# A change to a kernel

A Trainium2 kernel in Tile. Each change is traced through the code before it is run; then its result is given, and at the end why.

## The inputs

From the reference program:

~~~python
D_MODEL = 1024
BATCH = 1
SEQ = 512
DEPTH = 1
HEAD_DIM = 64
D_MIX = D_MODEL
NSA_WIDTH = D_MIX // 2
NSA_HEADS = NSA_WIDTH // HEAD_DIM
NSA_KV_HEADS = 2
NSA_GQA = NSA_HEADS // NSA_KV_HEADS
KV_WIDTH = NSA_KV_HEADS * HEAD_DIM
CMP_BLOCK = 32
CMP_STRIDE = 16
CMP_HIDDEN = 2 * HEAD_DIM
SEL_BLOCK = 64
SEL_TOPK = 16
WINDOW = 512
Q_BLOCK = 64
N_BRANCH = 3
RWKV_WIDTH = D_MIX - NSA_WIDTH
RWKV_HEADS = RWKV_WIDTH // HEAD_DIM
DECAY_LORA = 64
AAA_LORA = 64
GATE_LORA = 128
D_FF = 4 * D_MODEL
RMS_EPS = 1e-6
GN_EPS = HEAD_DIM * 1e-5
NEG_BIG = -1e30
FORCED_SCORE = 1e6
NSA_SIZES = (NSA_WIDTH,) + (KV_WIDTH,) * 6 + (NSA_HEADS * N_BRANCH,)
RWKV_SIZES = (RWKV_WIDTH,) * 3 + (DECAY_LORA, AAA_LORA, GATE_LORA)
NSA_COLS = sum(NSA_SIZES)
RWKV_COLS = sum(RWKV_SIZES)
D_IN_PROJ = NSA_COLS + RWKV_COLS
kernel_name = 'hybrid_nsa_rwkv7_layer'
_first_inputs = setup_inputs
_narrow_inputs = setup_inputs
~~~

The reference program's inputs, by name, type and shape:

~~~text
x: float32 [1, 512, 1024]
ln_mix_g: float32 [1, 1024]
w_in: float32 [1, 1024, 3096]
nsa_gate_b: float32 [1, 24]
q_norm_g: float32 [1, 64]
kc_norm_g: float32 [1, 64]
ks_norm_g: float32 [1, 64]
kw_norm_g: float32 [1, 64]
cmp_k_pos: float32 [1, 32, 64]
cmp_k_w1: float32 [1, 2048, 128]
cmp_k_w2: float32 [1, 128, 64]
cmp_v_pos: float32 [1, 32, 64]
cmp_v_w1: float32 [1, 2048, 128]
cmp_v_w2: float32 [1, 128, 64]
rwkv_mu: float32 [1, 1792]
rwkv_w0: float32 [1, 512]
rwkv_w2: float32 [1, 64, 512]
rwkv_a0: float32 [1, 512]
rwkv_a2: float32 [1, 64, 512]
rwkv_g2: float32 [1, 128, 512]
rwkv_k_k: float32 [1, 512]
rwkv_k_a: float32 [1, 512]
rwkv_r_k: float32 [1, 8, 64]
rwkv_lnx_w: float32 [1, 512]
rwkv_lnx_b: float32 [1, 512]
w_out: float32 [1, 1024, 1024]
ln_ffn_g: float32 [1, 1024]
w_ff1: float32 [1, 1024, 4096]
w_ff2: float32 [1, 4096, 1024]
~~~

## The kernel

This version passes the check below. Parts that the changes do not touch are left out, as marked.

~~~python
import math
from contextlib import ExitStack
import numpy as np
import concourse.bass as bass
import concourse.tile as tile
from concourse import mybir
from concourse._compat import with_exitstack
F32 = mybir.dt.float32
F32R = mybir.dt.float32r
I32 = mybir.dt.int32
AF = mybir.ActivationFunctionType
ALU = mybir.AluOpType
AX = mybir.AxisListType
T = 512
AHEAD = 4
SCA = [(0, b) for b in range(2)]
SCG = [(h, b) for h in range(2, 4) for b in range(2)]
PRI = (1, 2, 2.2, 2.1)
D = 1024
NT = 4
ZG = 0
YLO = ['c', 'c', 'yy', 'yy']
ORD = ['v0', 'v1', 'cmp', 'kv0', 'kv1', 'q0', 'q1']
PIN = 6
FPP = lambda i, g, n: False
WOG = lambda b, k: b == 0
GATE = [('attn', 3, 1)]
WOC = ('sc', 3, 0)
PRW = (6.5, 6.6, 6.7, 4)
OPO = [(i, b) for b in range(2) for i in range(NT)]
PD = 3
SCP, SCD = 0.85, 0.0
DEEP = 1
YA, YB = (0.45, 0.5), (0.43, 0.4)
LS, FV = 4, 12
UNITS = [(i, g) for g in range(2) for i in range(NT)]
KD = 8
NSA = 1304
RW0 = 1304
DFF = 4096
DECAY = math.exp(-0.5)
BIG = 1e33
PLACES = {
    'wr': (2144, 2), 'wh': (2144, 3), 'wl': (2144, 3), 'n8': (8192, 4), 'c': (2048, 6),
    'zk': (2048, 4), 'zr': (2048, 4), 'zv': (2048, 4), 'e': (2080, 5),
    'ar': (2048, 4), 'uv': (2048, 4), 'ga': (2048, 2), 'yl': (2048, 8), 'qu': (2048, 1), 'lv': (2048, 1),
    'bk': (4096, 1), 'inv': (1024, 6), 'sn': (1024, 1), 'yy': (2048, 2), 'o': (2048, 1),
    'kt': (2048, 8), 'vh': (2048, 4), 'qq': (2048, 7), 'tb': (2048, 1), 'cs': (1024, 4),
}
C_ID = 0
C_GM = 128
C_TRI = 256
C_LM = 384
C_EYE = 544
C_IND = 576
C_BS = 578
C_HM = 706
C_N1 = 708
C_DIST = 0
C_CD = 512
C_CV = 640
C_SLQ = 641
C_SLM = 649
C_N2 = 657
def make_consts():
    c = np.zeros((128, C_N1), np.float32)
    c2 = np.zeros((128, C_N2), np.float32)
    p = np.arange(128)
    s = p % 64
    c[:, C_ID:C_ID + 128] = np.eye(128)
    t64 = np.arange(64)
    c[:, C_GM:C_GM + 64] = s[:, None] < t64[None]
    c[:, C_GM + 64:C_GM + 128] = s[:, None] <= t64[None]
    c[:, C_TRI:C_TRI + 128] = (p[:, None] <= p[None]) & (p[:, None] // 64 == p[None] // 64)
    s32 = p % 32
    t32 = np.arange(32)
    for l in range(5):
        m = 1 << l
        c[:, C_LM + 32 * l:C_LM + 32 * l + 32] = ((t32[None] // m) % 2 == 1) & (s32[:, None] // m == t32[None] // m - 1)
    c[:, C_HM:C_HM + 2] = (p[:, None] // 32) % 2 == np.arange(2)[None]
    c[:, C_EYE:C_EYE + 32] = s32[:, None] == t32[None]
    d = p[:, None] - np.arange(512)[None] + 384
    c2[:, C_DIST:C_DIST + 512] = np.where(d >= 0, d, BIG)
    for i in range(4):
        dc = 128 * i + p[:, None] - 16 * t32[None] - 31
        c2[:, C_CD + 32 * i:C_CD + 32 * i + 32] = np.where((dc >= 0) & (t32[None] < 31), dc, BIG)
    c2[:, C_CV] = p >= 31
    c[:, C_IND:C_IND + 2] = p[:, None] // 64 == np.arange(2)[None]
    c[:, C_BS:C_BS + 128] = p[:, None] // 64 == p[None] // 64
    c2[:, C_SLQ:C_SLQ + 8] = 2.0 ** np.arange(1, 9)
    c2[:, C_SLM:C_SLM + 8] = 2.0 ** -np.arange(1, 9)
    return np.concatenate([c, c2], axis=1)
@with_exitstack
def layer(ctx: ExitStack, tc: tile.TileContext, A, cst, out, dbg=None):
    nc = tc.nc
    PSUM = bass.MemoryType.PSUM
    V, S, G, PE = nc.vector, nc.scalar, nc.gpsimd, nc.tensor
    def dump(name, ap):
        if dbg and name in dbg:
            nc.sync.dma_start(dbg[name], ap)
    def bc(ap, shape):
        return ap.to_broadcast(shape)
    clock = [0.0]
    done = {}
    def merge(streams):
        live = [[pr, n, g_, clock[0], None] for n, (pr, g_) in enumerate(streams)]
        while live:
            for s_ in live:
                if s_[4] is not None and s_[4]():
                    s_[4] = None
                    s_[3] = max(s_[3], clock[0])
            can = [s_ for s_ in live if s_[4] is None]
            assert can, [s_[0] for s_ in live]
            ready = [s_ for s_ in can if s_[3] <= clock[0]]
# ... lines 115 to 118 left out
            try:
                r_ = next(s_[2])
            except StopIteration:
                r_ = None
            if r_ is None:
                live.remove(s_)
                continue
            if callable(r_):
                s_[4] = r_
            else:
                clock[0] += r_[0]
                s_[3] = clock[0] + r_[1]
    cp = ctx.enter_context(tc.tile_pool(name="cp", bufs=1))
    sm = ctx.enter_context(tc.tile_pool(name="sm", bufs=2))
    up = ctx.enter_context(tc.tile_pool(name="up", bufs=1))
    psA = ctx.enter_context(tc.tile_pool(name="psA", bufs=1, space=PSUM))
    def bank(tag, n):
        return lambda shape, name, dt=F32: psA.tile(shape, dt, name=name, tag=tag, bufs=n)
    ps, pi_, pq_, pz_ = bank("ps", 1), bank("pi", 1), bank("pq", 1), bank("pz", 1)
    pa_, pb_ = bank("pa", 2), bank("pb", 2)
    def at(place, shape, name, dt=F32):
        size, n = PLACES[place]
        assert int(np.prod(shape[1:])) * 4 <= size
        return up.tile(shape, dt, name=name, tag=place, bufs=n)
    def cycle(*places):
        k = [0]
        def f(shape, name, dt=F32):
            k[0] += 1
            return at(places[(k[0] - 1) % len(places)], shape, name, dt)
        return f
    def small(n, name):
        return sm.tile([128, n], F32, name=name, tag=name, bufs=1 if n == 32 else 2)
    X = [[at('kt', [128, 512], "x") for _ in range(2)] for _ in range(NT)]
    def load_x(i):
        for b in range(2):
            nc.sync.dma_start(X[i][b], A['x'][0, i * 128:(i + 1) * 128, b * 512:(b + 1) * 512])
    for i in range(2):
        load_x(i)
    CT = cp.tile([128, C_N1], F32, name="CT")
    MH = cp.tile([128, 32], F32, name="MH")
    G.memset(MH, -0.5)
    MO = cp.tile([128, 4], F32, name="MO")
    G.memset(MO, -1.0)
    nc.sync.dma_start(CT[:, 0:C_GM], cst[:, 0:C_GM])
    ident = CT[:, C_ID:C_ID + 128]
    GM = CT[:, C_GM:C_GM + 128]
    TRI = CT[:, C_TRI:C_TRI + 128]
    IND = CT[:, C_IND:C_IND + 2]
    def gain_load(src, place):
        g_ = [at(place[b], [128, 512], "gain") for b in range(2)]
        for b in range(2):
            nc.sync.dma_start(g_[b], src[0:1, b * 512:(b + 1) * 512].partition_broadcast(128))
        return g_
    g1 = gain_load(A['ln_mix_g'], ('vh', 'vh'))
    for i in range(2, NT):
        load_x(i)
    w_in = A['w_in'][0].rearrange("(k p) n -> p k n", p=128)
    first = []
    for h in range(2):
        first.append(at('wr', [128, 2, 256], "wraw"))
        nc.sync.dma_start(first[h], w_in[:, 2 * h:2 * h + 2, RW0 + 6 * 256:RW0 + 7 * 256])
    later = []
    def load(dst, src):
        later.append((dst, src))
    def load_some(n):
        for _ in range(min(n, len(later))):
            nc.sync.dma_start(*later.pop(0))
    NV = 70
    vrow = at('vh', [NV, 128], "vrow")
    o = 0
    VO = {}
    def vload(key, src, rows):
        nonlocal o
        VO[key] = o
        load(vrow[o:o + rows, :], src)
        o += rows
    def vload_perm(key, src):
        nonlocal o
        VO[key] = o
        for p in range(2):
            load(
                vrow[o + 2 * p:o + 2 * p + 2, :].rearrange("e (f d) -> e f d", f=2),
                src[p * 256:(p + 1) * 256].rearrange("(f e d) -> e f d", f=2, e=2))
        o += 4
    load(CT[:, C_GM:C_N1], cst[:, C_GM:C_N1])
    mu = A['rwkv_mu'][0]
    vload('mu', mu[0:1024].rearrange("(k p) -> k p", p=128), 8)
    vload_perm('mu8', mu[1024:1536])
    vload('mu12', mu[1536:1792].rearrange("(k p) -> k p", p=128), 2)
    for key, nm in (('kk', 'rwkv_k_k'), ('ka', 'rwkv_k_a')):
        vload(key, A[nm][0].rearrange("(k p) -> k p", p=128), 4)
# ... lines 210 to 212 left out
    vload('pk', A['cmp_k_pos'][0].rearrange("(a e) d -> a (e d)", e=2), 16)
    vload('pv', A['cmp_v_pos'][0].rearrange("(a e) d -> a (e d)", e=2), 16)
    nv = o
    VEC = cp.tile([128, nv], F32, name="VEC")
    OMU = cp.tile([128, 14], F32, name="OMU")
    KAH = cp.tile([128, 4], F32, name="KAH")
    KAC = cp.tile([128, 4], F32, name="KAC")
    def vec(key, j=0, n=1):
        return VEC[:, VO[key] + j:VO[key] + j + n]
    def feature_vectors():
        pvec = ps([128, nv], "pvec")
        PE.transpose(pvec, vrow[0:nv, :], ident[0:nv, 0:nv])
        V.tensor_copy(VEC, pvec)
        V.tensor_scalar(OMU, vec('mu', 0, 14), -1.0, 1.0, op0=ALU.mult, op1=ALU.add)
        V.tensor_scalar(KAH, vec('ka', 0, 4), 0.5, None, op0=ALU.mult)
        V.tensor_scalar(KAC, vec('ka', 0, 4), -0.5, 1.0, op0=ALU.mult, op1=ALU.add)
    def rsqrt(v, n, key, p=128):
        y = small(n, "rs_y" + key)[0:p]
        G.tensor_tensor(y, v, MH[0:p, 0:n], op=ALU.pow)
        return y
    w_raw, w_hi, w_lo = cycle('wr'), cycle('wh'), cycle('wl')
    def split(raw, shape, hi=None, lo=None, eng=V):
        hi = (hi or w_hi)(shape, "whi", F32R)
        lo = (lo or w_lo)(shape, "wlo", F32R)
        S.copy(hi, raw)
        eng.tensor_tensor(lo, raw, hi.bitcast(F32), op=ALU.subtract)
        return hi, lo
    def wload(src, a, b, perm=False, hi=None, lo=None):
        if first:
            raw = first.pop(0)
        else:
            raw = w_raw([128, a, b], "wraw")
            nc.sync.dma_start(raw, src)
        if not perm:
            return split(raw, [128, a, b], hi, lo)
        hi = w_hi([128, a, b], "whi", F32R)
        lo = w_lo([128, a, b], "wlo", F32R)
        for k in range(a):
            r_ = raw[:, k].rearrange("p (f e d) -> p e f d", f=2, e=2)
            h_ = hi[:, k].rearrange("p (e f d) -> p e f d", f=2, e=2)
            S.copy(h_, r_)
            V.tensor_tensor(lo[:, k].rearrange("p (e f d) -> p e f d", f=2, e=2), r_, h_.bitcast(F32),
                            op=ALU.subtract)
        return hi, lo
    def mm3(o_, l, r, first, last):
        PE.matmul(o_, l[0], r[0], start=first, stop=False)
        PE.matmul(o_, l[0], r[1], start=False, stop=False)
        PE.matmul(o_, l[1], r[0], start=False, stop=last)
    def norm_T(i, x_, gain, NH_, NL_, place, pool, raw=None):
        ss = small(2, "ss")
        tmp = [at(place, [128, 512], "nt") for _ in range(2)]
        for b in range(2):
            S.activation(tmp[b], x_[b], AF.Square, scale=1.0 / 32, accum_out=ss[:, b:b + 1])
        vv = small(1, "vv")
        V.scalar_tensor_tensor(vv, ss[:, 0:1], 1e-6, ss[:, 1:2], op0=ALU.add, op1=ALU.add)
        rs = rsqrt(vv, 1, 'n')
        for b in range(2):
            V.scalar_tensor_tensor(tmp[b], x_[b], rs, gain[b], op0=ALU.mult, op1=ALU.mult)
            pt = pool([128, 4, 128], "pt")
            for kk in range(4):
                PE.transpose(pt[:, kk, :], tmp[b][:, kk * 128:(kk + 1) * 128], ident)
            S.copy(NH_[b][:, i], pt)
            if raw:
                S.copy(raw[b], pt)
            V.tensor_tensor(NL_[b][:, i], pt, NH_[b][:, i].bitcast(F32), op=ALU.subtract)
    XH = [at('n8', [128, NT, 4, 128], "XH", F32R) for _ in range(2)]
    XL = [at('n8', [128, NT, 4, 128], "XL", F32R) for _ in range(2)]
    for i in range(NT):
        norm_T(i, X[i], g1, XH, XL, 'qq', pa_)
    def xk(k, i0=0, i1=NT):
        return XH[k // 4][:, i0:i1, k % 4, :], XL[k // 4][:, i0:i1, k % 4, :]
    def xt(k, i):
        return XH[k // 4][:, i, k % 4, :], XL[k // 4][:, i, k % 4, :]
    t4 = lambda ap: ap.rearrange("p (i t) -> p i t", t=128)
    SG = at('c', [128, T], "SG")
    THA = at('c', [128, T], "THA")
    XA = at('c', [128, T], "XA")
# ... lines 290 to 292 left out
    SEL = THA[96:104, :].rearrange("p (a b) -> p a b", b=64)
    RST = XA[96:104, :].rearrange("p (i t) -> p i t", i=NT)
    load(W2A[0:64, :], A['rwkv_w2'][0])
    load(W2A[64:65, :], A['rwkv_w0'][0:1, :])
    load(A2A[0:64, :], A['rwkv_a2'][0])
    load(A2A[64:65, :], A['rwkv_a0'][0:1, :])
    for p in range(2):
        for e in range(2):
            load(
                G2P[:, 2 * p + e, :].rearrange("r (f d) -> r f d", f=2),
                A['rwkv_g2'][0][:, p * 256:(p + 1) * 256].rearrange("r (f e d) -> r e f d", f=2, e=2)[:, e])
    G.tensor_copy(SEL, bc(ident[96:104, 96:104].unsqueeze(2), [8, 8, 64]))
    Z = {}
    sh_at = cycle('yy', 'yy', 'o')
    def shift_mix(pa, m, outs):
        tmp = sh_at([128, T], "sh")
        G.memset(tmp[:, 0:1], 0.0)
        S.activation(tmp[:, 1:T], pa[:, 0:T - 1], AF.Copy, scale=vec('mu', m))
        n = T // len(outs)
        for i, o_ in enumerate(outs):
            V.scalar_tensor_tensor(o_, pa[:, i * n:(i + 1) * n], OMU[:, m:m + 1], tmp[:, i * n:(i + 1) * n],
                                   op0=ALU.mult, op1=ALU.add)
    COLS = {'cmp': (512, 256, False), 'kv0': (768, 268, False), 'kv1': (1036, 268, False),
            'q0': (0, 256, False), 'q1': (256, 256, False)}
    COLS.update({f'v{b}': (RW0 + 1024 + 256 * b, 256, True) for b in range(2)})
    BLOCKS = [(RW0 + 6 * 256, 256, False), (RW0 + 512, 256, False), (RW0 + 768, 256, False), (RW0, 256, False),
              (RW0 + 256, 256, False)] + [COLS[n] for n in ORD]
    def turn_of(n):
        k = ORD.index(n)
        return lambda: ('in', ORD[k - 1]) in done if k else 'rw_kr' in done
    PIECES = [(c0, n, perm, h) for c0, n, perm in BLOCKS for h in range(4)]
    ahead = []
    turn = [0]
    pos_ = [0]
    def piece(c0, h):
        while len(ahead) < 3 and pos_[0] < len(PIECES):
            c_, n, perm, h_ = PIECES[pos_[0]]
            first = pos_[0] < 4
            ahead.append((c_, h_, wload(w_in[:, 2 * h_:2 * h_ + 2, c_:c_ + n], 2, n, perm,
                                        cycle('zv') if first else None, cycle('zr') if first else None)))
            pos_[0] += 1
        c_, h_, w_ = ahead.pop(0)
        assert (c_, h_) == (c0, h)
        return w_
    def feat_cols(c0, use, halves=False):
        turn[0] ^= 1
        pas = [(pa_, pb_)[turn[0]]([128, T], "pa") for _ in range(2)]
        W = []
        for a in range(2 if halves else 1):
            i0, i1 = (2 * a, 2 * a + 2) if halves else (0, NT)
            for h in range(4):
                if a == 0:
                    W.append(piece(c0, h))
                hi, lo = W[h]
                for kk in range(2):
                    k = 2 * h + kk
                    for j in range(2):
                        js = slice(j * 128, (j + 1) * 128)
                        mm3(t4(pas[j])[:, i0:i1], (hi[:, kk, js], lo[:, kk, js]), xk(k, i0, i1), k == 0, k == KD - 1)
                    yield 1.3 * (i1 - i0) / NT, 0.0
        for j in range(2):
            use(j, pas[j])
    def zt(kind):
        Z[kind] = [at('z' + kind, [128, 4, 128], kind) for _ in range(NT)]
    def rw_in():
        WA = at('e', [128, T], "WA")
        for n, y_ in enumerate(feat_cols(RW0 + 6 * 256, lambda j, pa: shift_mix(pa, 12 + j, [WA if j == 0 else SG]),
                                         halves=True)):
            load_some(LS)
            if n == FV:
                feature_vectors()
            yield y_
        S.activation(THA[0:64, :], WA[0:64, :], AF.Tanh)
        S.copy(XA[0:64, :], WA[64:128, :])
        G.memset(THA[64:65, :], 1.0)
        G.memset(XA[64:65, :], 1.0)
        S.activation(SG, SG, AF.Tanh, scale=0.5)
        V.tensor_scalar(SG, SG, 0.5, 0.5, op0=ALU.mult, op1=ALU.add)
        pss = ps([128, NT, 8], "pss")
        def use_k(f, pa):
            shift_mix(pa, 4 + f, [z_[:, f, :] for z_ in Z['k']])
            sq = at('e', [128, NT, 128], "sq")
            for i in range(NT):
                S.activation(sq[:, i, :], Z['k'][i][:, f, :], AF.Square, scale=vec('kk', f))
            for i in range(NT):
                PE.matmul(pss[:, i, 2 * f:2 * f + 2], sq[:, i, :], IND, start=True, stop=True)
        zt('k')
        for b in range(2):
            yield from feat_cols(RW0 + (2 + b) * 256, lambda j, pa: use_k(2 * b + j, pa))
        yield 0.0, 0.0
        vss = small(32, "vss")
# ... lines 384 to 394 left out
    def rw_v():
        zt('v')
        for b in range(2):
            yield turn_of(f'v{b}')
            yield from feat_cols(COLS[f'v{b}'][0],
                                 lambda j, pa: shift_mix(pa, 8 + 2 * b + j, [z_[:, 2 * b + j, :] for z_ in Z['v']]))
            done['in', f'v{b}'] = 1
        done['rw_in'] = 1
    cv = lambda ap, c: ap[:, :, c * 64:(c + 1) * 64]
    c8 = lambda ap: ap.rearrange("p f (c t) -> p (f c) t", c=2)
    ROW = (slice(0, 64), slice(64, 128))
    ST = {}
    state = {'S': None}
    YR = [None] * NT
    def rw_prep(i):
# ... lines 410 to 412 left out
        ZR, ZK = Z['r'][i], Z['k'][i]
# ... lines 414 to 416 left out
        S.activation(u1, pu, AF.Tanh, scale=0.5)
        V.tensor_scalar(u1, u1, 1.0, None, op0=ALU.add)
# ... lines 419 to 422 left out
        PP = at('e', [128, 8, 65], "PP")
        IP = at('e', [128, 8, 64], "IP")
        DC = sm.tile([128, 8], F32, name="DC", tag="DC")
        G.memset(PP[:, :, 0:1], 1.0)
        S.activation(PP[:, :, 1:65], c8(pc), AF.Exp, scale=-0.5 * DECAY)
        S.activation(IP, c8(pc), AF.Exp, scale=0.5 * DECAY)
# ... lines 429 to 433 left out
        S.activation(ta, pa, AF.Tanh, scale=0.5)
# ... lines 435 to 443 left out
        G.tensor_tensor(ZK, ZK, mk, op=ALU.mult)
        BK = at('bk', [128, 8, 2, 64], "BK")
        ba = at('e', [128, 4, 128], "ba")
        V.scalar_tensor_tensor(ba, ta, 1.0, kkn, op0=ALU.add, op1=ALU.mult)
# ... lines 448 to 452 left out
        AR = [at('ar', [128, 4, 2, 64], "AR") for _ in range(2)]
# ... lines 454 to 459 left out
        GA = [at('ga', [128, 8, 64], f"GA{e}") for e in range(2)]
        YL = [[at('yl', [128, 4, 2, 64], f"YL{e}") for c in range(2)] for e in range(2)]
# ... lines 462 to 483 left out
    def rw_vals(i):
        yield lambda: ('pg', i) in done and 'rw_in' in done and (i < 2 or ('chain', i - 2) in done)
        st = ST[i]
        ZR, ZK, ZV = Z['r'][i], Z['k'][i], Z['v'][i]
        pv = ps([128, 2, 2, 128], "pv")
# ... lines 489 to 493 left out
        UV = [at('uv', [128, 8, 64], f"UV{e}") for e in range(2)]
# ... lines 495 to 505 left out
        V.tensor_tensor(ZV, pbn, ZV, op=ALU.mult)
# ... lines 507 to 510 left out
        GA = st['GA']
        for b_ in range(8):
            for e in range(2):
                PE.matmul(pl[ROW[e], b_, :], GA[e][ROW[1 - e], b_, :], UV[e][ROW[1 - e], b_, :], start=True, stop=True)
        LV = at('lv', [128, 8, 64], "LV")
# ... lines 516 to 519 left out
    def rw_inv(i):
        yield lambda: ('pg', i) in done and (i < 1 or ('inv', i - 1) in done)
        st = ST[i]
        GA = st['GA']
        QL = at('inv', [128, 8, 32], "QL")
        for g in range(4):
            rows = slice(32 * g, 32 * g + 32)
            f_ = V.tensor_copy if g % 2 else S.copy
            f_(QL[rows], GA[g // 2][rows, :, 32 * (g % 2):32 * (g % 2) + 32])
        QU = at('qu', [128, 8, 64], "QU")
        for e in range(2):
            r0 = slice(64 * e, 64 * e + 32)
            (V.tensor_copy if e else S.copy)(QU[r0, :, 32:64], GA[e][r0, :, 32:64])
        done['ql', i] = 1
        def qm(l):
            t_ = at('inv', [128, 8, 32], "qm")
            (G if l else V).tensor_tensor(t_, QL, bc(CT[:, None, C_LM + 32 * l:C_LM + 32 * l + 32], [128, 8, 32]), op=ALU.mult)
            return t_
        Q = at('inv', [128, 8, 32], "Q")
        V.tensor_tensor(Q, qm(0), bc(CT[:, None, C_EYE:C_EYE + 32], [128, 8, 32]), op=ALU.add)
        def tr(q):
            t_ = at('inv', [128, 8, 32], "Tn")
            V.transpose(t_.rearrange("p a b -> p (a b)"), q.rearrange("p a b -> p (a b)"))
            return t_
        Tm = tr(Q)
        def mm32(o_, l, r):
            for b_ in range(8):
                for g in range(4):
                    rows = slice(32 * g, 32 * g + 32)
                    PE.matmul(o_[rows, b_, :], l[rows, b_, :], r[rows, b_, :], start=True, stop=True)
        for l in range(1, 5):
            pz = pi_([128, 8, 32], "pz")
            mm32(pz, qm(l), Tm)
            Zt = at('inv', [128, 8, 32], "Z")
            S.copy(Zt, pz)
            yield 0.9, 0.9
            pd = pi_([128, 8, 32], "pd")
            mm32(pd, Q, Zt)
            Tn = at('inv', [128, 8, 32], "Tn")
            V.tensor_tensor(Tn, Tm, pd, op=ALU.add)
            Tm = Tn
            Q = tr(Tm)
            yield 0.9, 1.4
        pz = pi_([128, 8, 32], "pz")
        for b_ in range(8):
            for e in range(2):
                r0, r1 = slice(64 * e, 64 * e + 32), slice(64 * e + 32, 64 * e + 64)
                PE.matmul(pz[r1, b_, :], QU[r0, b_, 32:64], Tm[r0, b_, :], start=True, stop=True)
        Zt = at('inv', [128, 8, 32], "Z")
        for e in range(2):
            r1 = slice(64 * e + 32, 64 * e + 64)
            S.copy(Zt[r1], pz[r1])
        yield 0.5, 0.9
        px = pi_([128, 8, 32], "px")
        for b_ in range(8):
            for e in range(2):
                r0, r1 = slice(64 * e, 64 * e + 32), slice(64 * e + 32, 64 * e + 64)
# ... lines 577 to 586 left out
    def rw_chain(q):
        i, c = divmod(q, 2)
        st = ST[i]
        cs = slice(4 * c, 4 * c + 4)
        S_ = state['S']
        AR, UV, YL, QU, LV, DC = (st[k] for k in ('AR', 'UV', 'YL', 'QU', 'LV', 'DC'))
        if c == 0:
            st['YY'] = at('yy', [128, 8, 64], "YY")
        YY = st['YY']
# ... lines 596 to 610 left out
        py = pq_([128, 2, 4, 64], "py")
# ... lines 612 to 628 left out
    def rw_out(i):
        st = ST[i]
        YY = st['YY']
        mean = small(8, "mean")
        V.tensor_reduce(mean, YY, axis=AX.X, op=ALU.add)
        V.tensor_scalar(mean, mean, 1.0 / 64, None, op0=ALU.mult)
        V.tensor_tensor(YY, YY, bc(mean.unsqueeze(2), [128, 8, 64]), op=ALU.subtract)
        sq = at('o', [128, 8, 64], "sqy")
        S.activation(sq, YY, AF.Square)
        var = small(8, "var")
        V.tensor_reduce(var, sq, axis=AX.X, op=ALU.add)
        V.tensor_scalar(var, var, 1.0 / 64, 64e-5, op0=ALU.mult, op1=ALU.add)
        rs = rsqrt(var, 8, 'o')
        V.tensor_tensor(YY, YY, bc(rs.unsqueeze(2), [128, 8, 64]), op=ALU.mult)
        yield 0.0, 5.0
        pt = ps([128, 2, 2, 2, 64], "pty")
        for c in range(2):
            for p in range(2):
                PE.transpose(pt[:, c, p].rearrange("p a b -> p (a b)"),
                             YY[:, 4 * c + 2 * p:4 * c + 2 * p + 2, :].rearrange("p a b -> p (a b)"), ident)
        Y1 = at('o', [128, 4, 128], "Y1")
        for p in range(2):
            for e in range(2):
                S.activation(Y1[:, 2 * p + e, :].rearrange("p (c t) -> p c t", c=2), pt[:, :, p, 1 - e, :],
                             AF.Identity, bias=vec('lnb', 2 * p + e), scale=vec('lnw', 2 * p + e))
        G.tensor_tensor(Y1, Y1, st['ZV'], op=ALU.add)
        pgt = ps([128, 4, 128], "pgt")
        for kt in range(4):
            PE.matmul(pgt[:, kt, :], G2P[:, kt, :], SG[:, i * 128:(i + 1) * 128], start=True, stop=True)
        YR[i] = at('zk', [128, 4, 128], "YR")
        V.tensor_tensor(YR[i], Y1, pgt, op=ALU.mult)
        dump(f'YR{i}', YR[i])
        done['out', i] = 1
        yield 1.3, 0.0
    def rw_scan():
        for i in range(NT):
            yield lambda: ('inv', i) in done and ('vals', i) in done
            yield from rw_chain(2 * i)
            yield from rw_chain(2 * i + 1)
            done['chain', i] = 1
    def rw_outs():
        for i in range(NT):
            yield lambda: ('chain', i) in done
            yield from rw_out(i)
    CT2 = cp.tile([128, C_N2], F32, name="CT2")
    load(CT2, cst[:, C_N1:C_N1 + C_N2])
    identr = cp.tile([128, 128], F32R, name="identr")
    DIST = CT2[:, C_DIST:C_DIST + 512]
    GK = cp.tile([128, 3, 64], F32, name="GK")
    GB = cp.tile([128, 24], F32, name="GB")
    GT = cp.tile([128, NT, 24], F32, name="GT")
    KCT = cp.tile([128, 2, 32], F32, name="KCT")
    VCM = cp.tile([128, 2, 4, 64], F32, name="VCM")
    KT, VH, QT = {}, {}, {}
    YN = [None] * NT
    def nsa_consts():
        gq = at('cs', [128, 4, 64], "gq")
        for j, nm in enumerate(('q_norm_g', 'ks_norm_g', 'kw_norm_g', 'kc_norm_g')):
            nc.sync.dma_start(gq[:, j, :], A[nm][0:1, :].partition_broadcast(128))
        for j in range(3):
            V.scalar_tensor_tensor(GK[:, j, :], gq[:, 0, :], -0.125, gq[:, 1 + j, :], op0=ALU.mult, op1=ALU.mult)
        nc.sync.dma_start(GB, A['nsa_gate_b'][0:1, :].partition_broadcast(128))
        V.tensor_copy(identr, ident)
    def tok_cols(c0, n, use):
        pas = [(pa_ if i < 2 else pb_)([128, 512], "pa") for i in range(NT)]
        for h in range(4):
            hi, lo = piece(c0, h)
            for kk in range(2):
                k = 2 * h + kk
                for i in range(NT):
                    mm3(pas[i][:, 0:n], xt(k, i), (hi[:, kk, :], lo[:, kk, :]), k == 0, k == KD - 1)
                    if i % 2:
                        yield 0.7, 0.0
        for i in range(NT):
            use(i, pas[i][:, 0:n])
    def compress(kind, ckv):
        w1 = [at('kt', [128, 4, 128], "cw1") for _ in range(4)]
        w1v = A[('cmp_k_w1', 'cmp_v_w1')[kind]][0].rearrange("(a p) h -> p a h", p=128)
        for a_ in range(4):
            nc.sync.dma_start(w1[a_], w1v[:, 4 * a_:4 * a_ + 4])
        w2 = at('cs', [128, 64], "cw2")
        nc.sync.dma_start(w2, A[('cmp_k_w2', 'cmp_v_w2')[kind]][0])
        XP = []
        for a in range(2):
            pos = vec('pk' if kind == 0 else 'pv', 8 * a, 8)
            xp = at('qq', [128, 8, 2, 31], "XP")
            for kv in range(2):
# ... lines 716 to 728 left out
        V.tensor_scalar(t1, t1, 0.044715, 1.0, op0=ALU.mult, op1=ALU.add)
        V.tensor_tensor(t1, t1, ph, op=ALU.mult)
        S.activation(t1, t1, AF.Tanh, scale=math.sqrt(2.0 / math.pi))
        V.scalar_tensor_tensor(gl, t1, 1.0, ph, op0=ALU.add, op1=ALU.mult)
# ... lines 733 to 738 left out
        yield 0.2, 1.0
        pc_ = pz_([32, 2, 64], "pc_")
        for kv in range(2):
            PE.matmul(pc_[:, kv, :], gt[:, kv, :], w2, start=True, stop=True)
        cm = at('cs', [32, 2, 64], "cm")
        S.activation(cm, pc_, AF.Copy, scale=0.5)
        yield 0.5, 5.0
        if kind == 0:
            sq = at('cs', [32, 2, 64], "cms")
            S.activation(sq, cm, AF.Square)
            s2 = small(2, "s2")
            V.tensor_reduce(s2[0:32], sq, axis=AX.X, op=ALU.add)
            V.tensor_scalar(s2[0:32], s2[0:32], 1.0 / 64, 1e-6, op0=ALU.mult, op1=ALU.add)
            r2 = rsqrt(s2[0:32], 2, 'c', p=32)
            V.tensor_tensor(cm, cm, bc(r2.unsqueeze(2), [32, 2, 64]), op=ALU.mult)
            cd = at('cs', [32, 2, 2, 64], "cd")
            for h in range(2):
                V.tensor_tensor(cd[:, :, h, :], cm, bc(GK[0:32, None, 2, :], [32, 2, 64]), op=ALU.mult)
            pkt = pz_([128, 2, 32], "pkt")
            for kv in range(2):
                PE.transpose(pkt[:, kv, :], cd[:, kv].rearrange("p a b -> p (a b)"), ident[0:32, 0:32])
            S.copy(KCT, pkt)
        else:
            G.memset(VCM, 0.0)
            for h in range(4):
                G.tensor_copy(VCM[32 * h:32 * h + 32, :, h, :], cm)
        done['cmp', kind] = 1
    def compress_both(ckv):
        for kind in range(2):
            yield from compress(kind, ckv[kind])
    def keys(b, kb):
        yield lambda: ('xp', 1) in done
        sq = at('qq', [128, NT * 2, 64], "sqk")
        k8 = kb.rearrange("p i k d -> p (i k) d")
        S.activation(sq, k8, AF.Square)
        s8 = small(8, "s8")
        V.tensor_reduce(s8, sq, axis=AX.X, op=ALU.add)
        V.tensor_scalar(s8, s8, 1.0 / 64, 1e-6, op0=ALU.mult, op1=ALU.add)
        r8 = rsqrt(s8, 8, 'kk')
        V.tensor_tensor(k8, k8, bc(r8.unsqueeze(2), [128, 8, 64]), op=ALU.mult)
        V.tensor_tensor(k8, k8, bc(GK[:, None, b, :], [128, 8, 64]), op=ALU.mult)
        KD = [[at('qq', [128, 4, 2, 64], "KD", F32R) for _ in range(2)] for _ in range(2)]
        for a in range(2):
            src = bc(k8[:, 4 * a:4 * a + 4].unsqueeze(2), [128, 4, 2, 64])
            S.copy(KD[0][a], src)
            V.tensor_tensor(KD[1][a], src, KD[0][a].bitcast(F32), op=ALU.subtract)
        yield 0.0, 7.0
        for hl in range(2):
            for kv in range(2):
                pk_ = pz_([128, 4, 128], "pk_", F32R)
# ... lines 789 to 794 left out
    def queries(g, QR):
# ... lines 796 to 810 left out
        for i in range(NT):
            QD = at('wr', [128, 4, 2, 64], "QD", F32R)
# ... lines 813 to 822 left out
    def nsa_in():
# ... lines 824 to 826 left out
        def cmp_in(j, pa):
            for kv in range(2):
                S.copy(ckv[j][kv][0:64, :], pa[ROW[kv], :])
                V.tensor_copy(ckv[j][kv][64:128, 0:T - 1], pa[ROW[kv], 1:T])
# ... lines 831 to 854 left out
        for b in range(2):
# ... lines 856 to 858 left out
            if b == 0:
                more.append((5, keys(0, kb[0])))
        more.append((5, keys(1, kb[1])))
        g_ = GT.rearrange("p i c -> p (i c)")
        S.activation(g_, g_, AF.Tanh, scale=0.5)
        V.tensor_scalar(g_, g_, 0.5, 0.5, op0=ALU.mult, op1=ALU.add)
        gts0 = GT[:, 0].rearrange("p (h b) -> p b h", b=3)
        V.tensor_scalar(gts0[:, 0], gts0[:, 0], CT2[:, C_CV:C_CV + 1], None, op0=ALU.mult)
        done['gates'] = 1
        for g in range(2):
            yield turn_of(f'q{g}')
            QR = [at('qq', [128, 2, 256], "QR") for _ in range(2)]
            yield from tok_cols(256 * g, 256, lambda i, pa: S.copy(QR[i // 2][:, i % 2], pa))
            done['in', f'q{g}'] = 1
            more.append((5, queries(g, QR)))
        done['nsa_in'] = 1
    AT = {}
    def gate_over(z, g_):
        if ZG:
            G.tensor_tensor(z, z, MO[:, 0:4], op=ALU.pow)
        else:
            V.reciprocal(z, z)
        (G if ZG else V).tensor_tensor(z, z, g_, op=ALU.mult)
    def attns(f_):
        for i, g in UNITS:
            yield from f_(i, g)
    def attn_scores(i, g):
        yield lambda: (UNITS.index((i, g)) < 2 or ('attn',) + UNITS[UNITS.index((i, g)) - 2] in done) and all(k in done for k in ('gates', ('cmp', 0), ('cmp', 1), ('keys', 0), ('keys', 1), ('q', i, g)))
        w = (i + 1) * 128
        hb = max(1, 512 // w) if w != 384 else 1
# ... lines 889 to 891 left out
        for h in range(4):
            PE.matmul(pcs[:, h, :], Qt[:, h, :].bitcast(F32), KCT[:, g, :], start=True, stop=True)
        pc = at('cs', [128, 4, 32], "pcm")
        mnc = small(4, "mnc")
        zc = small(4, "zc")
        for h in range(4):
            V.tensor_tensor_reduce(out=pc[:, h], in0=pcs[:, h], in1=CT2[:, C_CD + 32 * i:C_CD + 32 * i + 32],
                                   scale=2.0 ** -(4 * g + h + 1), scalar=3e38,
                                   op0=ALU.add, op1=ALU.min, accum_out=mnc[:, h:h + 1])
            S.activation(pc[:, h], pc[:, h], AF.Exp, bias=mnc[:, h:h + 1], scale=-1.0, accum_out=zc[:, h:h + 1])
        gate_over(zc, gts[:, 0])
        V.tensor_tensor(pc, pc, bc(zc.unsqueeze(2), [128, 4, 32]), op=ALU.mult)
        yield 0.9, 0.0
        P = []
        for br in range(2):
            P_ = at('n8', [128, 4, 512], "P")
            mn = small(4, "mn")
            z = small(4, "z")
            for h0 in range(0, 4, hb):
                sc = pa_([128, hb, w], "sc")
                for h in range(h0, h0 + hb):
                    for hl in range(2):
                        PE.matmul(sc[:, h - h0, :], Qt[:, h, :],
                                  KT[br, g, hl].rearrange("p i t -> p (i t)")[:, 0:w], start=hl == 0, stop=hl == 1)
                for h in range(h0, h0 + hb):
                    p_ = P_[:, h, 0:w]
                    V.tensor_tensor_reduce(out=p_, in0=sc[:, h - h0, :], in1=DIST[:, 512 - w:512],
                                           scale=2.0 ** -(4 * g + h + 1), scalar=3e38,
                                           op0=ALU.add, op1=ALU.min, accum_out=mn[:, h:h + 1])
                    S.activation(p_, p_, AF.Exp, bias=mn[:, h:h + 1], scale=-1.0, accum_out=z[:, h:h + 1])
                yield SCP * hb * w / 512, SCD * hb * w / 512
            gate_over(z, gts[:, 1 + br])
            for h in range(4):
                if (h, br) in SCA:
                    S.activation(P_[:, h, 0:w], P_[:, h, 0:w], AF.Copy, scale=z[:, h:h + 1])
                else:
                    (G if (h, br) in SCG else V).tensor_scalar(P_[:, h, 0:w], P_[:, h, 0:w], z[:, h:h + 1], None, op0=ALU.mult)
            P.append(P_)
        pct = pb_([128, 128], "pct")
        PE.transpose(pct, pc.rearrange("p h n -> p (h n)"), ident)
        pcT = at('cs', [128, 128], "pcT")
        S.copy(pcT, pct)
        AT[i, g] = P, pcT
        yield 0.9, 0.0
        done['sc', i, g] = 1
    def attn_values(i, g):
        yield lambda: ('sc', i, g) in done
        yield 0.0, 2.0
        P, pcT = AT[i, g]
        pv = pz_([128, 512], "pv")
        steps = [(br, j) for br in range(2) for j in range(i + 1)]
        made = []
        for n in range(len(steps) + DEEP):
            if n < len(steps):
                br, j = steps[n]
                pt = pb_([128, 4, 128], "pT")
                for h in range(4):
                    PE.transpose(pt[:, h, :], P[br][:, h, j * 128:(j + 1) * 128], ident)
                ptf = pt.rearrange("p h t -> p (h t)")
                if FPP(i, g, n):
                    th = at(('wh', 'wl')[n % 2], [128, 512], "th")
                    S.copy(th, ptf)
                    made.append((th,))
                else:
                    th = at('wh', [128, 512], "th", F32R)
                    tl = at('wl', [128, 512], "tl", F32R)
                    S.copy(th, ptf)
                    V.tensor_tensor(tl, ptf, th.bitcast(F32), op=ALU.subtract)
                    made.append((th, tl))
                yield YA
            m = n - DEEP
            if m >= 0:
                br, j = steps[m]
                v = VH[j][:, 2 * br + g].rearrange("p a b -> p (a b)")
                last = m == len(steps) - 1
                fp = len(made[m]) == 1
                PE.matmul(pv, v.bitcast(F32) if fp else v, made[m][0], start=m == 0, stop=last and fp)
                if m == 0:
                    for h in range(4):
                        PE.matmul(pv[0:64, h * 128:(h + 1) * 128], VCM[:, g, h, :], pcT, start=False, stop=False)
                if not fp:
                    PE.matmul(pv, v, made[m][1], start=False, stop=last)
                yield (YB[0] * (2 if fp else 1), YB[1])
        yield 0.0, 0.3
        tb = at('tb', [64, 512], "tb")
        S.copy(tb, pv[64:128, :])
        if YN[i] is None:
            YN[i] = at('zr', [128, 4, 128], "YN")
        pvv = pv.rearrange("p (a e t) -> p a e t", a=2, e=2)
        tbv = tb.rearrange("p (a e t) -> p a e t", a=2, e=2)
        for e in range(2):
# ... lines 983 to 985 left out
    WO = {}
    Y2 = [[None, None] for _ in range(NT)]
    NH, NL = [], []
    YS = {}
    WPL = [['ar'] * 2 + ['uv'] * 2 + ['yl'] * 8 + ['uv'] * 2 + ['ar'] * 2, ['kt'] * 8 + ['qq'] * 7 + ['o']]
    def wo_load():
        for b in range(2):
            yield lambda: (('vals', NT - 1) in done and ('pg', NT - 1) in done and WOC in done) if b == 0 else ('sc',) + UNITS[-1] in done
            cs = slice(512 * b, 512 * b + 512)
            nxt = cycle(*WPL[b])
# ... lines 996 to 1009 left out
    def ysplit_n():
        for i in range(NT):
            yield lambda: ('attn', i, 0) in done and ('attn', i, 1) in done and ('pg', NT - 1) in done
            YS['n', i] = split(YN[i], [128, 4, 128], cycle('c'), cycle('vh'))
    def ysplit_r():
        nxt = cycle(*YLO)
        for i in range(NT):
            yield lambda: ('out', i) in done and ('vals', NT - 1) in done
            YS['r', i] = split(YR[i], [128, 4, 128], cycle('e'), nxt)
    def outproj():
        for i, b in OPO:
                yield lambda: ('n', i) in YS and ('r', i) in YS and ('wo', b) in done and all(z in done for z in GATE)
                Y2[i][b] = at(('zv', 'zr')[b], [128, 512], "y2")
                nc.sync.dma_start(Y2[i][b], A['x'][0, i * 128:(i + 1) * 128, b * 512:(b + 1) * 512])
                pa = pa_([128, 512], "pa")
                for k in range(KD):
                    y_ = YS['nr'[k // 4], i]
                    mm3(pa, (y_[0][:, k % 4, :], y_[1][:, k % 4, :]), WO[b, k], k == 0, k == KD - 1)
                V.tensor_tensor(Y2[i][b], Y2[i][b], pa, op=ALU.add)
                yield 5.2, 0.0
                done['op', i, b] = 1
    TT = [[], []]
    def norms():
# ... lines 1033 to 1037 left out
        R = []
        for i in range(NT):
# ... lines 1040 to 1052 left out
            T_ = [at('e', [128, 4, 128], "traw") for _ in range(4)]
# ... lines 1054 to 1061 left out
    more = []
# ... lines 1063 to 1100 left out
    def nk(k, i0, i1):
        return NH[k // 4][:, i0:i1, k % 4, :], NL[k // 4][:, i0:i1, k % 4, :]
    def tk(n, k):
        return TT[0][n][k // 2][:, k % 2, :], TT[1][n][k // 2][:, k % 2, :]
# ... lines 1105 to 1114 left out
        G.tensor_tensor(s1, q[1][0], q[1][1], op=ALU.add)
        yield split(q[0][0], sh, hi_at, lo_at)
        V.tensor_tensor(s2, s1, q[0][0], op=ALU.subtract)
        yield split(s2, sh, hi_at, lo_at)
        G.tensor_tensor(s3, q[0][0], q[1][0], op=ALU.subtract)
# ... lines 1120 to 1123 left out
        V.tensor_tensor(s4, q[0][1], s2, op=ALU.subtract)
        yield split(s4, sh, hi_at, lo_at)
    DIRECT = 2
    jobs = []
    def ahead_of(gens, n):
        buf = []
        for g_ in gens:
            for w_ in g_:
                buf.append(w_)
                if len(buf) > n:
                    yield buf.pop(0)
        yield from buf
    def direct(b):
        for h in range(4):
            yield wload(w1v[:, 2 * h:2 * h + 2, 256 * b:256 * b + 256], 2, 256, False,
                        hi_at if b else cycle('zk'), lo_at if b else cycle('ar'))
    def rows(half):
        for k in range(16 * half, 16 * half + 16):
            for b in range(2):
                yield wload(A['w_ff2'][0, k * 128:(k + 1) * 128, 512 * b:512 * b + 512].unsqueeze(1), 1, 512, False,
                            hi_at, lo_at)
# ... lines 1145 to 1148 left out
    H = []
    def pair_direct(b):
        pas = [q_([128, T], "pa") for q_ in ((pb_, pb_) if b % 2 else (ps, pi_))]
        W = []
# ... lines 1153 to 1172 left out
        def prod(rhs):
            p_ = next(bank8)([128, 256], "pw")
            hi, lo = next(weights)
            for k in range(4):
                r_ = rhs(k)
                mm3(t4(p_) if len(r_[0].shape) == 3 else p_, (hi[:, k, :], lo[:, k, :]), r_, k == 0, k == 3)
            return p_
        def plus(o_, *ab):
            V.tensor_tensor(o_, *ab, op=ALU.add)
# ... lines 1182 to 1196 left out
    def rounds(*a):
        while True:
            yield from a
# ... lines 1200 to 1223 left out
_INS = ['x', 'ln_mix_g', 'w_in', 'nsa_gate_b', 'q_norm_g', 'kc_norm_g', 'ks_norm_g', 'kw_norm_g',
# ... lines 1225 to 1227 left out
def kernel(**inputs):
# ... lines 1229 to 1232 left out
    for name in _INS:
        a = np.ascontiguousarray(inputs[name])
        arrays[f"in_{name}_dram"] = a
        args[name] = nc.dram_tensor(f"in_{name}_dram", a.shape, mybir.dt.from_np(a.dtype), kind="ExternalInput").ap()
    c = make_consts()
    arrays["in_consts_dram"] = c
    cst = nc.dram_tensor("in_consts_dram", c.shape, F32, kind="ExternalInput").ap()
    out = nc.dram_tensor("out_0_dram", (1, T, D), F32, kind="ExternalOutput").ap()
# ... lines 1241 to 1245 left out
~~~

## The check

Each version is built for the chip and then run in the instruction-level simulator with its race detector on. The run must end, and the outputs must be finite and agree with the reference within bounds. A version can fail by a data race, a semaphore race, a deadlock, NaN or inf, wrong values, a read of memory that it has not written, or a refusal by the build. The simulator fills memory that was never written with NaN and refuses most reads of bytes that still belong to an earlier tile. Tile gives a tile its slot at its first write; tiles of one tag take their slots in the order in which the code first writes them, while other ready work may be reordered; a deadlock over slots is found when the kernel is built. The race detector takes semaphore waits and drains, with what follows from them, as order. Queue order serves between TensorE's matmuls and transposes, except in the row-tile case below; on another engine it does not order a compute instruction's write after an earlier compute instruction's read, whatever the distance. It also counts as data races, when nothing orders them, two engines on one PSUM bank and 32-partition quadrant, reads included; two matmuls from different row tiles of one tiling mode into one bank and quadrant; and two Pool instructions in which different Q7 cores both read or both write the same 16 partitions, the cores being counted from each operand's start partition. A wait on an engine's compute instruction covers its earlier compute instructions. Most reads of SBUF or PSUM bytes last written under another tensor's name are refused, padding included.

## Change 1, to the kernel above

~~~diff
--- before.py
+++ after.py
@@ -18,6 +18,11 @@
 PRI = (1, 2, 2.2, 2.1)
 D = 1024
 NT = 4
+WARM, WN = 0, 512
+N2, N3 = 1, 4
+FQ = 'g x0 id x1 w0 w1 x2 x3 w2 w3'.split()
+SQV = [(0, 1)]
+SELN = 13
 ZG = 0
 YLO = ['c', 'c', 'yy', 'yy']
 ORD = ['v0', 'v1', 'cmp', 'kv0', 'kv1', 'q0', 'q1']
@@ -136,6 +141,12 @@
         return lambda shape, name, dt=F32: psA.tile(shape, dt, name=name, tag=tag, bufs=n)
     ps, pi_, pq_, pz_ = bank("ps", 1), bank("pi", 1), bank("pq", 1), bank("pz", 1)
     pa_, pb_ = bank("pa", 2), bank("pb", 2)
+    def cycle_of(*fs):
+        k = [0]
+        def f(*a):
+            k[0] += 1
+            return fs[(k[0] - 1) % len(fs)](*a)
+        return f
     def at(place, shape, name, dt=F32):
         size, n = PLACES[place]
         assert int(np.prod(shape[1:])) * 4 <= size
@@ -152,14 +163,11 @@
     def load_x(i):
         for b in range(2):
             nc.sync.dma_start(X[i][b], A['x'][0, i * 128:(i + 1) * 128, b * 512:(b + 1) * 512])
-    for i in range(2):
-        load_x(i)
     CT = cp.tile([128, C_N1], F32, name="CT")
     MH = cp.tile([128, 32], F32, name="MH")
     G.memset(MH, -0.5)
     MO = cp.tile([128, 4], F32, name="MO")
     G.memset(MO, -1.0)
-    nc.sync.dma_start(CT[:, 0:C_GM], cst[:, 0:C_GM])
     ident = CT[:, C_ID:C_ID + 128]
     GM = CT[:, C_GM:C_GM + 128]
     TRI = CT[:, C_TRI:C_TRI + 128]
@@ -169,14 +177,32 @@
         for b in range(2):
             nc.sync.dma_start(g_[b], src[0:1, b * 512:(b + 1) * 512].partition_broadcast(128))
         return g_
-    g1 = gain_load(A['ln_mix_g'], ('vh', 'vh'))
-    for i in range(2, NT):
-        load_x(i)
     w_in = A['w_in'][0].rearrange("(k p) n -> p k n", p=128)
     first = []
-    for h in range(2):
-        first.append(at('wr', [128, 2, 256], "wraw"))
-        nc.sync.dma_start(first[h], w_in[:, 2 * h:2 * h + 2, RW0 + 6 * 256:RW0 + 7 * 256])
+    for q in FQ:
+        if q[0] == 'x':
+            load_x(int(q[1]))
+        elif q == 'id':
+            nc.sync.dma_start(CT[:, 0:C_GM], cst[:, 0:C_GM])
+        elif q == 'g':
+            grow = at('bk', [1, D], "grow")
+            nc.sync.dma_start(grow, A['ln_mix_g'][0:1, :])
+        else:
+            h = int(q[1])
+            first.append(at(('wr', 'uv')[h // 2], [128, 2, 256], "wraw"))
+            nc.sync.dma_start(first[h], w_in[:, 2 * h:2 * h + 2, RW0 + 6 * 256:RW0 + 7 * 256])
+    NPL = cycle_of(pz_, ps)
+    ones = at('e', [1, 128], "ones")
+    G.memset(ones, 1.0)
+    g1 = [b_([128, 512], "gain") for b_ in (pi_, pq_)]
+    for b in range(2):
+        PE.matmul(g1[b], ones, grow[:, b * 512:(b + 1) * 512], start=True, stop=True)
+    if WARM:
+        wz = at('e', [128, 512], "wz")
+        G.memset(wz, 0.0)
+        pw_ = pb_([128, 512], "pwz")
+        for _ in range(WARM):
+            PE.matmul(pw_[:, 0:WN], wz[:, 0:128], wz[:, 0:WN], start=True, stop=True)
     later = []
     def load(dst, src):
         later.append((dst, src))
@@ -262,7 +288,11 @@
         ss = small(2, "ss")
         tmp = [at(place, [128, 512], "nt") for _ in range(2)]
         for b in range(2):
-            S.activation(tmp[b], x_[b], AF.Square, scale=1.0 / 32, accum_out=ss[:, b:b + 1])
+            if raw is None and (i, b) in SQV:
+                V.tensor_tensor_reduce(out=tmp[b], in0=x_[b], in1=x_[b], scale=1.0 / D, scalar=0.0,
+                                       op0=ALU.mult, op1=ALU.add, accum_out=ss[:, b:b + 1])
+            else:
+                S.activation(tmp[b], x_[b], AF.Square, scale=1.0 / 32, accum_out=ss[:, b:b + 1])
         vv = small(1, "vv")
         V.scalar_tensor_tensor(vv, ss[:, 0:1], 1e-6, ss[:, 1:2], op0=ALU.add, op1=ALU.add)
         rs = rsqrt(vv, 1, 'n')
@@ -277,7 +307,7 @@
             V.tensor_tensor(NL_[b][:, i], pt, NH_[b][:, i].bitcast(F32), op=ALU.subtract)
     XH = [at('n8', [128, NT, 4, 128], "XH", F32R) for _ in range(2)]
     XL = [at('n8', [128, NT, 4, 128], "XL", F32R) for _ in range(2)]
-    for i in range(NT):
+    for i in range(2):
         norm_T(i, X[i], g1, XH, XL, 'qq', pa_)
     def xk(k, i0=0, i1=NT):
         return XH[k // 4][:, i0:i1, k % 4, :], XL[k // 4][:, i0:i1, k % 4, :]
@@ -301,7 +331,6 @@
             load(
                 G2P[:, 2 * p + e, :].rearrange("r (f d) -> r f d", f=2),
                 A['rwkv_g2'][0][:, p * 256:(p + 1) * 256].rearrange("r (f e d) -> r e f d", f=2, e=2)[:, e])
-    G.tensor_copy(SEL, bc(ident[96:104, 96:104].unsqueeze(2), [8, 8, 64]))
     Z = {}
     sh_at = cycle('yy', 'yy', 'o')
     def shift_mix(pa, m, outs):
@@ -359,8 +388,13 @@
         for n, y_ in enumerate(feat_cols(RW0 + 6 * 256, lambda j, pa: shift_mix(pa, 12 + j, [WA if j == 0 else SG]),
                                          halves=True)):
             load_some(LS)
+            for m_, i in ((N2, 2), (N3, 3)):
+                if n == m_:
+                    norm_T(i, X[i], g1, XH, XL, 'qq', NPL)
             if n == FV:
                 feature_vectors()
+            if n == SELN:
+                G.tensor_copy(SEL, bc(ident[96:104, 96:104].unsqueeze(2), [8, 8, 64]))
             yield y_
         S.activation(THA[0:64, :], WA[0:64, :], AF.Tanh)
         S.copy(XA[0:64, :], WA[64:128, :])
@@ -678,7 +712,7 @@
     GB = cp.tile([128, 24], F32, name="GB")
     GT = cp.tile([128, NT, 24], F32, name="GT")
     KCT = cp.tile([128, 2, 32], F32, name="KCT")
-    VCM = cp.tile([128, 2, 4, 64], F32, name="VCM")
+    VCM = cp.tile([128, 2, 2, 64], F32R, name="VCM")
     KT, VH, QT = {}, {}, {}
     YN = [None] * NT
     def nsa_consts():
@@ -759,9 +793,11 @@
                 PE.transpose(pkt[:, kv, :], cd[:, kv].rearrange("p a b -> p (a b)"), ident[0:32, 0:32])
             S.copy(KCT, pkt)
         else:
-            G.memset(VCM, 0.0)
+            c2_ = at('cs', [32, 2, 2, 64], "cm2", F32R)
+            S.copy(c2_[:, :, 0, :], cm)
+            V.tensor_tensor(c2_[:, :, 1, :], cm, c2_[:, :, 0, :].bitcast(F32), op=ALU.subtract)
             for h in range(4):
-                G.tensor_copy(VCM[32 * h:32 * h + 32, :, h, :], cm)
+                G.tensor_copy(VCM[32 * h:32 * h + 32], c2_.bitcast(F32))
         done['cmp', kind] = 1
     def compress_both(ckv):
         for kind in range(2):
@@ -929,8 +965,9 @@
             P.append(P_)
         pct = pb_([128, 128], "pct")
         PE.transpose(pct, pc.rearrange("p h n -> p (h n)"), ident)
-        pcT = at('cs', [128, 128], "pcT")
-        S.copy(pcT, pct)
+        pcT = at('cs', [128, 2, 128], "pcT", F32R)
+        S.copy(pcT[:, 0], pct)
+        V.tensor_tensor(pcT[:, 1], pct, pcT[:, 0].bitcast(F32), op=ALU.subtract)
         AT[i, g] = P, pcT
         yield 0.9, 0.0
         done['sc', i, g] = 1
@@ -967,8 +1004,11 @@
                 fp = len(made[m]) == 1
                 PE.matmul(pv, v.bitcast(F32) if fp else v, made[m][0], start=m == 0, stop=last and fp)
                 if m == 0:
-                    for h in range(4):
-                        PE.matmul(pv[0:64, h * 128:(h + 1) * 128], VCM[:, g, h, :], pcT, start=False, stop=False)
+                    for hl in range(2):
+                        for h in range(4):
+                            r_ = slice(32 * h, 32 * h + 32)
+                            PE.matmul(pv[:, h * 128:(h + 1) * 128], VCM[r_, g].rearrange("p a b -> p (a b)"),
+                                      pcT[r_, hl], start=False, stop=False)
                 if not fp:
                     PE.matmul(pv, v, made[m][1], start=False, stop=last)
                 yield (YB[0] * (2 if fp else 1), YB[1])
~~~

### Trace

1. Hunks in order.
- Constants: `WARM=0`, `N2,N3=1,4`, `FQ`, `SQV=[(0,1)]`, `SELN=13`.
- `cycle_of`: alternates between PSUM allocators.
- Early `load_x` and `CT` loads removed; they reappear in the `FQ` loop.
- `FQ` loop: `grow` [1,1024] in tag 'bk'; four `first` tiles, two in 'wr' and two in 'uv'; `ones` [1,128] in 'e'; `g1` becomes two PSUM tiles (tags 'pi', 'pq') written by matmul; `NPL` cycles 'pz', 'ps'.
- `norm_T`: for (0,1) the square-sum moves to VectorE.
- First norm loop covers i=0,1; i=2,3 move into `rw_in` at n=1 and n=4.
- The `SEL` copy moves to n=13.
- `VCM` becomes [128,2,2,64] F32R, filled with hi/lo of `cm` on four 32-partition groups; new 'cs' tile `c2_`.
- `pcT` becomes [128,2,128] F32R hi/lo.
- `attn_values`: four full-height matmuls become eight K=32 matmuls on `r_` slices into `pv`.

2. Sizes and first writes. `grow` is 1024×4 = 4096 bytes, equal to 'bk' (4096). `first[2]`, `first[3]` are 2×256×4 = 2048 bytes, equal to 'uv'. `c2_` is 256×4 = 1024 and `pcT` 256×4 = 1024, equal to 'cs'. `VCM` shrinks from 2048 to 1024 bytes. `wload` pops `first` four times, for PIECES 0..3, which are h=0..3 of block `RW0 + 6*256`: the same columns the loop loaded. `grow` is written by its DMA and `ones` by `G.memset` before the matmul reads them; `grow` is released before the first `BK`.

3. `g1` in PSUM. The matmul is K=1, M=128, N=512 fp32, one bank each, `start=True`. In `V.scalar_tensor_tensor(tmp[b], x_[b], rs, gain[b], ...)` only `gain[b]` lies in PSUM; `x_[b]` and `rs` are SBUF, so the limit of one PSUM tensor input is met. Both gain matmuls read from partition 0 and write different banks. 'pi' and 'pq' have one slot each and are held until `norm_T(3)` at n=4; their next users, `rw_inv` and `rw_chain`, wait on `('pg', i)` and later marks, written after that point. The scale agrees: (x/32)² = x²/1024 and `scale=1.0 / D` on x·x.

4. Are tiles 2 and 3 normed before they are read? With `halves=True`, a=0 reads `xk(k, 0, 2)` and yields 4×2 = 8 times, n=0..7. a=1 reads `xk(k, 2, 4)` after the yield n=7. The norms at n=1 and n=4 precede it. `pas` holds both slots of 'pb' (`turn[0]` becomes 1), and the norms use `NPL`: b=0 on 'pz', b=1 on 'ps', each released after its copy and subtract. `pvec` takes 'ps' at n=12, after the last `pt`. There are 16 yields, so n=12 and n=13 are both reached. No slot cycle forms in these lines. The first reader of `SEL` is in left-out lines of `rw_prep`. The copy reads and writes partitions 96..103 on Pool; the later Pool write to `THA` is `THA[64:65]`, other partitions.

5. `VCM` fill. `S.copy` writes `c2_[:, :, 0, :]`, the subtract writes `[:, :, 1, :]`, so all of `c2_` is written. The four `G.tensor_copy(VCM[32*h:32*h+32], c2_.bitcast(F32))` all read partitions 0..31 and write groups starting at 0, 32, 64, 96. Counted from each operand's start partition, cores 0 and 1 read the same 16-partition chunks every time, and the four writes are disjoint: no two different cores on one chunk. The removed `G.memset(VCM, 0.0)` zeroed off-diagonal blocks; the four copies now cover all 128 partitions × 256 columns, so nothing unwritten remains. An F32 view is copied into an F32R tile on Pool; whether that is refused, the Trainium skill does not say, and this stays an open build risk.

6. Values of the new matmuls. `pct` has partitions (h n), 4×32. For head h, `VCM[r_, g]` is [32, 128] with hi in columns 0..63 and lo in 64..127, so rows 0..63 of `pv` get hi·p and rows 64..127 get lo·p. `S.copy(tb, pv[64:128, :])` suggests the halves are summed; the summing lines are left out. Step m=0 wrote all of `pv` with `start=True`, so the bits are set and the new matmuls accumulate. The arithmetic is consistent.

7. Banks of the new matmuls. `pv = pz_([128, 512], "pv")` is 512 fp32 columns, exactly one 2 KiB bank. Run for hl=0:
- h=0: operands on partitions 0..31, output `pv[:, 0:128]`.
- h=1: partitions 32..63, output `pv[:, 128:256]`.
- h=2: partitions 64..95, output `pv[:, 256:384]`.
- h=3: partitions 96..127, output `pv[:, 384:512]`.
Then hl=1 repeats h=0..3. The Trainium skill, "TensorE: Matmul & The Clock Gate", states that the row of the tile position follows the start partition of the operands, so these are row tiles 0, 32, 64, 96, each with K=32 and M=128: one tiling mode. It also states that such matmuls in distinct row groups run concurrently. Every output spans partitions 0..127, hence all four quadrants of the same bank.

8. What orders h=0 before h=1? They are neighbours on TensorE. Their outputs are disjoint columns and their inputs are only read, so no byte dependency joins them. Their inputs `VCM`, `pcT` were finished before h=0, and no instruction of another engine is written between them. Only queue order remains, which the check does not accept across row tiles. The Trainium skill, "PSUM — Partial Sum Buffer", states that different row tiles may not access one bank at once, that software must synchronise them, and that two such writes of one tiling mode into one bank and quadrant raise the collision error. The earlier code avoided it: `VCM[:, g, h, :]` and `pcT` spanned all 128 partitions, with zeros selecting the head. The passing `mm32` loop differs too: there `o_[rows, b_, :]` moves to another quadrant with each row tile. Here the quadrants are shared, and the pair h=0, h=1 is a conflict at the first unit (i=0, g=0), m=0.

9. Remaining: 'cs' slots. `c2_` is one more tile among four slots in `compress(1)`: `w2`, `cm`, `c2_`, and possibly `gt`, whose allocation is left out. `w2` is released after `pc_`, so `c2_` needs only `cm` beside it; the kind=0 branch already holds `cm`, `sq`, `cd`. In `attn_scores` the count is unchanged. `WARM` is 0, so that block emits nothing.

10. Weighing. Steps 2 to 4 and 9 close on printed lines. A build refusal over the F32R copy of step 5, or a slot cycle through left-out lines, would come earlier but is only possible. The conflict of steps 7 and 8 is present on every schedule: four row tiles write one bank on the same quadrants with queue order alone. The forecast is a data race on `pv` in `attn_values`, reported at the first attention unit.

Verdict before the run: it fails with a data race (chance of passing: 7 in 100).

### Result

The version failed with a data race.

~~~text
PsumBankConflict: PSUM bank conflict (core 0): PE WRITE(pv_4578) and the earlier PE WRITE(pv_4578) both use PSUM bank 6, partitions 0-31, and nothing orders them: the earlier instruction is PE instruction #2809 and engine PE is only synchronized with PE instructions through #2797. PSUM collision: two Tensor Engine matmuls from different row tiles (stationary operands at SBUF partitions 0 and 32, tiling mode 32x128) write the same PSUM bank quadrant (partitions 0-127 and 0-127) without ordering. The PE array runs different row tiles of one tiling mode concurrently; on trn2 this is NRT error 1004 (PSUM_COLLISION) at 4 or more fp32 columns per matmul and silently wrong sums at 1-2 columns.
Prior Instruction I-4618 :  PE Matmult out=[dt.float32@pv_4578_set:[[512, 128], [1, 128]]] in=[dt.float32r@pcT_4525_set:[[256, 32], [1, 128]], dt.float32r@VCM_176_set:[[256, 32], [1, 128]]] start_tensor_calc=False stop_tensor_calc=False tile_size=(32, 128) tile_position=(0, 0) 
Current Instruction I-4619 :  PE Matmult out=[dt.float32@pv_4578_set+128:[[512, 128], [1, 128]]] in=[dt.float32r@pcT_4525_set+8192:[[256, 32], [1, 128]], dt.float32r@VCM_176_set+8192:[[256, 32], [1, 128]]] start_tensor_calc=False stop_tensor_calc=False tile_size=(32, 128) tile_position=(32, 0) 
~~~

## Trying a fix

Steps 7 and 8 found it: PE instruction #2809 (I-4618) is h=0 at SBUF partition 0, I-4619 is h=1 at partition 32, both on `pv_4578`, bank 6. Synchronisation reaches only #2797. Masking `pcT` by head allows full-height matmuls, hence no row tiles.

~~~diff
--- before.py
+++ after.py
@@ -714,4 +714,5 @@
     KCT = cp.tile([128, 2, 32], F32, name="KCT")
     VCM = cp.tile([128, 2, 2, 64], F32R, name="VCM")
+    HSEL = cp.tile([128, 4], F32, name="HSEL")
     KT, VH, QT = {}, {}, {}
     YN = [None] * NT
@@ -724,4 +725,5 @@
         nc.sync.dma_start(GB, A['nsa_gate_b'][0:1, :].partition_broadcast(128))
         V.tensor_copy(identr, ident)
+        V.tensor_reduce(HSEL, ident.rearrange("p (h n) -> p h n", h=4), axis=AX.X, op=ALU.add)
     def tok_cols(c0, n, use):
         pas = [(pa_ if i < 2 else pb_)([128, 512], "pa") for i in range(NT)]
@@ -996,4 +998,11 @@
                     V.tensor_tensor(tl, ptf, th.bitcast(F32), op=ALU.subtract)
                     made.append((th, tl))
+                if n == 0:
+                    bd = []
+                    for hl in range(2):
+                        b_ = at(('wh', 'wl')[hl], [128, 4, 128], "bd", F32R)
+                        V.tensor_tensor(b_, bc(pcT[:, hl].bitcast(F32).unsqueeze(1), [128, 4, 128]),
+                                        bc(HSEL.unsqueeze(2), [128, 4, 128]), op=ALU.mult)
+                        bd.append(b_)
                 yield YA
             m = n - DEEP
@@ -1006,8 +1015,6 @@
                 if m == 0:
                     for hl in range(2):
-                        for h in range(4):
-                            r_ = slice(32 * h, 32 * h + 32)
-                            PE.matmul(pv[:, h * 128:(h + 1) * 128], VCM[r_, g].rearrange("p a b -> p (a b)"),
-                                      pcT[r_, hl], start=False, stop=False)
+                        PE.matmul(pv, VCM[:, g].rearrange("p a b -> p (a b)"),
+                                  bd[hl].rearrange("p h t -> p (h t)"), start=False, stop=False)
                 if not fp:
                     PE.matmul(pv, v, made[m][1], start=False, stop=last)
~~~

Both compressed matmuls now use all 128 rows, like their neighbours, so queue order serves. `HSEL` is one only where a partition belongs to head h, which keeps the sums. Each `bd` takes 2048 of 2144 bytes in 'wh' or 'wl'; with `th` or `tl` of steps 0 and 1 that makes three of three slots, two of them freed at m=0. Contention there with weight pieces could deadlock, and a later hidden fault is possible; a pass is likelier. Chance of passing: 80 in 100.

The patched version passed the check.

The patched version passed, so the build found no slot deadlock in 'wh' or 'wl' and the values agree; it was not run on a chip. The patch cures the fault: one row tile remains. It keeps the hi/lo split and the compact `VCM`, but gives up the K=32 row tiling and adds two VectorE masks per unit. The call of `nsa_consts`, which writes `HSEL`, and some users of 'wh' and 'wl' stand in left-out lines, so that the patch fits them is known from the pass alone. The printed code shows no other place to mend. No hunk was tested alone.

## Why change 1 failed

Row tiles of one tiling mode run concurrently and may not write one bank and quadrant without ordering, as the message and the pages cited in steps 7 and 8 state; disjoint columns do not help. By the message, a chip would raise error 1004 at this width (not run on a chip). Before the change, the operands spanned all 128 partitions, with zeros in `VCM` selecting the head, so queue order served.

The trace in hindsight. Steps 7 and 8 decided it, naming the pair h=0, h=1 on `pv`.

The results settle the doubts of steps 5 and 9: the build accepted the F32-view copy into the F32R `VCM` and found no slot cycle. Step 3's next users of 'pi' and 'pq', step 4's reader of `SEL`, step 6's summing of halves and step 9's `gt` rested on left-out lines. Step 10 was therefore wrong that steps 2 to 4 and 9 close on printed lines. The patched version keeps step 6's hi/lo arithmetic, and its outputs agreed with the reference.

To carry over. When a change slices matmul operands to different 32-partition starts, check each output's bank and quadrants: row tiles of one tiling mode writing one bank and quadrant can collide even on disjoint columns unless a semaphore wait or a drain orders them, and TensorE queue order does not separate them.
